# A change to a kernel

A Trainium2 kernel in raw Bass for eight cores. Each change is traced through the code before it is run; then its result is given, and at the end why.

## The inputs

From the reference program:

~~~python
D_MODEL = 1024
BATCH = 8
SEQ = 2048
DEPTH = 1
DEC_BATCH = 128
DEC_SEQ = 1
PAST_LEN = 16384
RET_HEADS = 4
RET_DK = 128
RET_DV = 256
RET_QK = RET_HEADS * RET_DK
RET_V = RET_HEADS * RET_DV
GDN_HEADS = 8
GDN_DK = 128
GDN_DV = 128
GDN_QK = GDN_HEADS * GDN_DK
GDN_V = GDN_HEADS * GDN_DV
CONV_W = 4
CONV_CH = 2 * GDN_QK + GDN_V
CHUNK = 64
N_MEM = 256
X_HEADS = 4
X_HD = D_MODEL // X_HEADS
D_FF = ((8 * D_MODEL + 3 * 256 - 1) // (3 * 256)) * 256
ROPE_BASE = 10000.0
EPS = 1e-6
IN_SIZES = (RET_QK, RET_QK, RET_V, RET_V, CONV_CH, GDN_V, GDN_HEADS, GDN_HEADS, D_MODEL, D_MODEL)
D_IN = RET_QK * 2 + RET_V * 2 + CONV_CH + GDN_V + 2 * GDN_HEADS + 2 * D_MODEL
def setup_inputs(seed: int = 0) -> dict:
    key = jax.random.key(seed)
    ks = jax.random.split(key, 40)
    f32 = jnp.float32
    L = DEPTH
    def nrm(k, shape, scale):
        return jax.random.normal(k, shape, f32) * scale
    def gain(k, shape):
        return 1.0 + 0.01 * jax.random.normal(k, shape, f32)
    dt = jnp.exp(jax.random.uniform(ks[0], (L, GDN_HEADS), f32, math.log(1e-3), math.log(1e-1)))
    dt_bias = dt + jnp.log(-jnp.expm1(-dt))
    a_log = jnp.log(jax.random.uniform(ks[1], (L, GDN_HEADS), f32, 1.0, 16.0))
    return {
        'x_prompt': nrm(ks[2], (BATCH, SEQ, D_MODEL), 1.0),
        'x_sample': nrm(ks[3], (DEC_BATCH, DEC_SEQ, D_MODEL), 1.0),
        'state_ret': nrm(ks[4], (L, DEC_BATCH, RET_HEADS, RET_DK, RET_DV), 0.1),
        'state_gdn': nrm(ks[5], (L, DEC_BATCH, GDN_HEADS, GDN_DK, GDN_DV), 0.1),
        'state_conv': nrm(ks[6], (L, DEC_BATCH, CONV_W - 1, CONV_CH), 1.0),
        'cache_mem_k': nrm(ks[7], (L, DEC_BATCH, N_MEM, X_HEADS, X_HD), 1.0),
        'cache_mem_v': nrm(ks[8], (L, DEC_BATCH, N_MEM, X_HEADS, X_HD), 1.0),
        'mem_prompt': nrm(ks[9], (BATCH, N_MEM, D_MODEL), 1.0),
        'norm_mix_g': gain(ks[10], (L, D_MODEL)),
        'w_in': nrm(ks[11], (L, D_MODEL, D_IN), D_MODEL ** -0.5),
        'ret_gn_g': gain(ks[12], (L, RET_V)),
        'w_branch_a': nrm(ks[13], (L, RET_V, D_MODEL), RET_V ** -0.5),
        'gdn_conv_w': nrm(ks[14], (L, CONV_W, CONV_CH), CONV_W ** -0.5),
        'gdn_a_log': a_log,
        'gdn_dt_bias': dt_bias,
        'gdn_norm_g': gain(ks[15], (L, GDN_DV)),
        'w_branch_b': nrm(ks[16], (L, GDN_V, D_MODEL), GDN_V ** -0.5),
        'w_out': nrm(ks[17], (L, D_MODEL, D_MODEL), D_MODEL ** -0.5),
        'norm_x_g': gain(ks[18], (L, D_MODEL)),
        'mem_norm_g': gain(ks[19], (L, D_MODEL)),
        'w_xq': nrm(ks[20], (L, D_MODEL, D_MODEL), D_MODEL ** -0.5),
        'w_xk': nrm(ks[21], (L, D_MODEL, D_MODEL), D_MODEL ** -0.5),
        'w_xv': nrm(ks[22], (L, D_MODEL, D_MODEL), D_MODEL ** -0.5),
        'w_xo': nrm(ks[23], (L, D_MODEL, D_MODEL), D_MODEL ** -0.5),
        'norm_ffn_g': gain(ks[24], (L, D_MODEL)),
        'w_gate': nrm(ks[25], (L, D_MODEL, D_FF), D_MODEL ** -0.5),
        'w_up': nrm(ks[26], (L, D_MODEL, D_FF), D_MODEL ** -0.5),
        'w_down': nrm(ks[27], (L, D_FF, D_MODEL), D_FF ** -0.5),
        'norm_final_g': gain(ks[28], (D_MODEL,)),
    }
~~~

## The kernel

This version passes the check below. Parts that the changes do not touch are left out, as marked.

~~~python
from contextlib import ExitStack
import math
import numpy as np
import concourse.bass as bass
import concourse.mybir as mybir
from concourse.bass_utils import run_bass_kernel_spmd
F32 = mybir.dt.float32
BF16 = mybir.dt.bfloat16
AF = mybir.ActivationFunctionType
ALU = mybir.AluOpType
AXX = mybir.AxisListType.X
NCORES = 8
# ... lines 13 to 16 left out
RH, RDK, RDV = 4, 128, 256
# ... lines 18 to 25 left out
NT = TB // 128
# ... lines 27 to 36 left out
    blk = lambda b: (idx[:, None] // b) == (idx[None, :] // b)
# ... lines 38 to 66 left out
WC = 256
NQ = 1024 // WC
CPT = WC // 128
# ... lines 70 to 112 left out
    def to(self, name, key, by=1):
        stage = STAGE.get(name, name)
        self.total[stage] = self.total.get(stage, 0) + by
        assert (name, key) not in self.values, (name, key)
        self.values[name, key] = self.total[stage]
        return self.sem(name), by
# ... lines 119 to 126 left out
    def bank(self, key):
        return self.noted("bank", key)
# ... lines 129 to 133 left out
    def wait_ge(self, name, key):
        v, stage = self.book.value(name, key), STAGE.get(name, name)
        if self.seen.get(stage, 0) < v:
            self.seen[stage] = v
            self.e.wait_ge(self.book.sem(name), v)
# ... lines 139 to 141 left out
    def take(self, key, n, name, free):
        while self.ring % n or (self.spare is not None and self.ring <= self.spare < self.ring + n):
            self.ring = (self.ring + 1) % 8
        b = self.ring
        for i in range(b, b + n):
            if i in self.held:
                self.wait_ge(*self.held[i])
            self.held[i] = (name, free)
        self.ring = (b + n) % 8
        self.book.note("bank", key, b)
        return b
def merge(*gens):
    gens = list(gens)
    while gens:
        for g in list(gens):
            try:
                next(g)
            except StopIteration:
                gens.remove(g)
def merge_with(fill, *gens):
    gens = list(gens)
    while gens:
        for i, g in enumerate(list(gens)):
            try:
                next(g)
            except StopIteration:
                gens.remove(g)
            if i == 0:
                next(fill, None)
        next(fill, None)
def weight_plan():
    full = lambda W: [(W, 0, 8, h * WC, WC) for h in range(NQ)]
    proj = [("w_in", 0, 8, c0, n) for _, c0, n, _ in PROJ_TILES]
# ... lines 175 to 177 left out
    post = full("w_out") + full("w_xq") + full("w_xo")
    for c0, n in FF_TILES:
        post += [("w_gate", 0, 8, c0, n), ("w_up", 0, 8, c0, n)]
    for h in range(NQ):
        post += [("w_down", r0, nk, h * WC, WC) for r0, nk in DOWN_PARTS]
    plan = full("w_xk") + full("w_xv") + full("w_xk") + proj + [("ph", n, 0, 0, 0) for n in range(1)] + branch
    for _ in range(NBLK - 1):
        plan += proj + post + branch
    return plan + post, len(proj), len(branch), len(post)
# ... lines 187 to 193 stand in the diff
    di = lambda name, shape: nc.dram_tensor(name, list(shape), F32, kind="ExternalInput").ap()
    do = lambda name, shape: nc.dram_tensor(name, list(shape), F32, kind="ExternalOutput").ap()
    xp = di("xp", [SEQ, D]); memp = di("memp", [NMEM, D])
    xs = di("xs", [NS, D]); sret = di("sret", [NS, RH, RDK, RDV]); sgdn = di("sgdn", [NS, GH, GDK, GDV])
    sconv = di("sconv", [NS, 3, CONV_CH]); cmk = di("cmk", [NS, NMEM, D]); cmv = di("cmv", [NS, NMEM, D])
# ... lines 199 to 211 left out
    with ExitStack() as es:
        K = Book(nc, es, first)
        space = [es, ""]
        sbt = lambda name, shape, dt=BF16: space[0].enter_context(nc.sbuf_tensor(name + space[1], list(shape), dt))
        PS = es.enter_context(nc.psum_tensor("PS", [128, 4096], F32))
        PSB = PS[:, :].bitcast(BF16)
        pb = lambda b, n=512, off=0: PS[:, b * 512 + off: b * 512 + off + n]
        pbb = lambda b, n=1024, off=0: PSB[:, b * 1024 + off: b * 1024 + off + n]
        h3 = lambda ap, i=128: ap.rearrange("p (h i) -> p h i", i=i)
# ... lines 221 to 235 left out
        for i, key in enumerate(plan):
# ... lines 237 to 240 left out
        for key, i in first_use.items():
# ... lines 242 to 306 left out
        def dve_norm_rows(E, P, n, xt):
            E.wait_ge("norm_sq", (n, P.nt - 1))
            E.e.tensor_scalar(out=P.sscol[0:P.tw, 0:P.nt], in0=P.sscol[0:P.tw, 0:P.nt], scalar1=1.0 / D, scalar2=EPS, op0=ALU.mult, op1=ALU.add).then_inc(*K.to("norm_ms", n))
# ... lines 310 to 312 left out
        def dve_norm_cols(E, P, n, gcol, dst, free):
            if free is not None:
                E.wait_ge(*free)
            for t in range(P.nt):
# ... lines 317 to 319 left out
                E.e.tensor_tensor(out=o, in0=pbb(b).rearrange("p (k i) -> p k i", i=128)[:, :, 0:P.tw],
                                  in1=gcol[:, 0:8].unsqueeze(2).to_broadcast([128, 8, P.tw]), op=ALU.mult).then_inc(*K.to("norm_T", (n, t)))
# ... lines 322 to 356 left out
        CINB = [sbt(f"CIN{i}", [128, 4 * (3 + TB)], F32) for i in range(2)]
        D1, GBm = [t[:, 0:1024] for t in CINB]
        CIN = [CINB[i // 4][:, (i % 4) * (3 + TB):(i % 4 + 1) * (3 + TB)] for i in range(8)]
        CEDGE = [t[:, :].rearrange("p (c t) -> p c t", t=3 + TB) for t in CINB]
        OG = sbt("OG", [128, 8 * TB], F32)
# ... lines 362 to 375 left out
        gsmT = [GS[:, t * 64:(t + 1) * 64] for t in range(NT)]
        GS3 = GS[:, :].rearrange("p (t c) -> p t c", c=64)
        N0 = [sbt(f"N0_{g}", [128, 512]) for g in range(2)]; N0T = [sbt(f"N0T_{g}", [128, 512]) for g in range(2)]
        WA = [sbt(f"WA_{g}", [128, 1024]) for g in range(2)]; WB = [sbt(f"WB_{g}", [128, 1024]) for g in range(2)]
# ... lines 380 to 388 stand in the diff
        RNS = [D1, GBm]
        wav = [WA[g][:, :].rearrange("p (h a i) -> p h a i", a=2, i=128) for g in range(2)]
        wbv = [WB[g][:, :].rearrange("p (h a i) -> p h a i", a=2, i=128) for g in range(2)]
        OR = ORX[:, 0:8 * TB]
# ... lines 393 to 402 left out
        tau_before = lambda blk, tau: (blk, tau - 1) if tau else (blk - 1, NT - 1)
        h4 = lambda ap: ap.rearrange("p (h a i) -> p h a i", a=2, i=128)
# ... lines 405 to 472 left out
        def act_sproj(E, kind, ncols, o):
            if kind in PJ_KINDS:
                key = pj_key(kind, o)
                E.wait_ge("mm", key)
                E.e.activation(out=pj_dst(kind, o, ncols), in_=pb(K.bank(key), ncols)[0:NS, :], func=AF.Copy).then_inc(*K.to("pj", key))
# ... lines 478 to 484 left out
        def dve_srope(E, kind, dst, scale):
# ... lines 486 to 495 left out
            for hf in range(2):
                E.wait_ge("s_rope", (kind, hf, 2))
                E.e.tensor_tensor(out=dst[hf], in0=dst[hf], in1=T1s[hf], op=ALU.add).then_inc(*K.to("s_rope", (kind, hf, 3)))
# ... lines 499 to 502 left out
        def dve_sprep(E):
            E.wait_ge("pj", pj_key("ba", 0))
            E.e.tensor_scalar(out=gs[:, 0:8], in0=BAs[:, 0:8], scalar1=-1.0, scalar2=None, op0=ALU.mult).then_inc(*K.to("s_dt", 0))
            E.e.tensor_tensor(out=gs[:, 8:16], in0=BAs[:, 8:16], in1=dtb_bc[0:NS, :], op=ALU.add).then_inc(*K.to("s_dt", 1))
# ... lines 507 to 553 left out
        def dve_sv(E):
# ... lines 555 to 559 left out
            for n in range(2):
                sl = slice(n * 512, (n + 1) * 512)
# ... lines 562 to 567 left out
        def act_sprep(E):
# ... lines 569 to 592 left out
            E.e.activation(out=EGB, in_=pb(K.bank("egb"), 128), func=AF.Copy).then_inc(*K.to("s_egb", 0))
            E.wait_ge("s_tr", "kTr")
            E.e.activation(out=kTr, in_=pb(K.bank(("st", "kTr")), 64), func=AF.Copy).then_inc(*K.to("s_fm", "kTr"))
# ... lines 596 to 665 left out
        def pe_smix(E):
            for s in range(NS + 1):
                b = s - 1
                if b >= 0:
                    E.wait_ge("s_srb", b); E.wait_ge("s_fm", "qTr")
                    bb = E.take(("sbo", b), 1, "s_or", b)
# ... lines 672 to 685 left out
                if b < NS:
                    E.wait_ge("s_v3", 3); E.wait_ge("s_bv3", 3); E.wait_ge("s_split", ("bv", 1, 4))
                    ba = E.take(("sra", b), 2, "s_sr", (b, RH - 1))
# ... lines 689 to 693 left out
                    for h in range(GH):
                        o = PS[:, bk * 512 + h * 128: bk * 512 + (h + 1) * 128]
                        E.e.matmul(o, lhsT=kTs[:, h * NS + b:h * NS + b + 1].to_broadcast([128, 128]), rhs=SGin[b % 3][:, h * 128:(h + 1) * 128], start=True, stop=False)
# ... lines 697 to 700 left out
        def dve_smix(E):
            for s in range(NS + 1):
                yield
                yield
                b = s
                if b < NS:
                    S, ba = SRin[b % 3], K.bank(("sra", b))
                    E.wait_ge("s_a", b); E.wait_ge("s_srp", (b, RH - 1)); E.wait_ge("s_fm", "kTr")
                    for h in range(RH):
                        sl = slice(h * 256, (h + 1) * 256)
                        E.e.scalar_tensor_tensor(out=S[:, sl], in0=PS[:, ba * 512 + h * 256: ba * 512 + (h + 1) * 256], scalar=kTr[:, h * NS + b:h * NS + b + 1], in1=S[:, sl],
                                                 op0=ALU.mult, op1=ALU.add).then_inc(*K.to("s_sr", (b, h)))
                yield
                if b < NS:
                    S, bk = SGin[b % 3], K.bank(("sgk", b))
                    E.wait_ge("s_k", b); E.wait_ge("s_sgp", (b, GH - 1))
                    for h in range(GH):
                        sl = slice(h * 128, (h + 1) * 128)
                        E.e.scalar_tensor_tensor(out=S[:, sl], in0=PS[:, bk * 512 + h * 128: bk * 512 + (h + 1) * 128], scalar=kTg[:, h * NS + b:h * NS + b + 1], in1=S[:, sl],
                                                 op0=ALU.mult, op1=ALU.add).then_inc(*K.to("s_sg", (b, h)))
                yield
        def act_smix(E):
            for s in range(NS + 1):
                b = s - 1
                if b >= 0:
                    E.wait_ge("s_sg", (b, GH - 1))
                    if b == 0:
# ... lines 728 to 730 left out
                    E.e.activation(out=SGob, in_=SGin[b % 3], func=AF.Copy).then_inc(*K.to("s_sgb", b))
                    E.wait_ge("s_b", b)
                    E.e.activation(out=hb(OR_s[:, :])[:, :, b], in_=pb(K.bank(("sbo", b)), 8), func=AF.Copy).then_inc(*K.to("s_or", b))
                yield
                if b >= 0:
                    E.wait_ge("s_o", b)
                    E.e.activation(out=hb(OG_s[:, :])[:, :, b], in_=pb(K.bank(("sgo", b)), 8), func=AF.Copy).then_inc(*K.to("s_og", b))
                b = s
                if b < NS:
                    S = SRin[b % 3]
                    E.wait_ge(f"s_ret_in{b % 3}", b)
                    for h in range(RH):
                        sl = slice(h * 256, (h + 1) * 256)
                        E.e.activation(out=S[:, sl], in_=S[:, sl], func=AF.Copy, scale=float(_GAM[h])).then_inc(*K.to("s_srp", (b, h)))
                yield
                if b < NS:
                    S = SGin[b % 3]
                    E.wait_ge("s_k", b)
                    for h in range(GH):
                        sl = slice(h * 128, (h + 1) * 128)
                        E.e.activation(out=S[:, sl], in_=S[:, sl], func=AF.Copy, scale=EGB[:, b * 8 + h:b * 8 + h + 1]).then_inc(*K.to("s_sgp", (b, h)))
                yield
                if b < NS:
# ... lines 754 to 758 left out
                    E.e.activation(out=SRob, in_=SRin[b % 3], func=AF.Copy).then_inc(*K.to("s_srb", b))
                yield
        def act_snorm(E):
            E.wait_ge("s_og", NS - 1); E.wait_ge("s_or", NS - 1); E.wait_ge("mm", (SB, "gb", 7))
            E.e.activation(out=Q.MRG[:, :], in_=OG_s[:, :], func=AF.Square).then_inc(*K.to("rn_sq", SB))
            E.e.activation(out=Q.ORg[:, :], in_=OR_s[:, :], func=AF.Copy).then_inc(*K.to("gn_b", SB))
# ... lines 765 to 772 left out
            E.e.activation(out=OG_s[:, 0:64], in_=pb(b, 64, 128), func=AF.Copy).then_inc(*K.to("gn_mu", SB))
# ... lines 774 to 790 left out
        def dve_snorm(E):
# ... lines 792 to 800 left out
            E.e.scalar_tensor_tensor(out=var, in0=var, scalar=-1.0, in1=pb(K.bank("snorm"), 64, 192), op0=ALU.mult, op1=ALU.add).then_inc(*K.to("gn_var", SB))
# ... lines 802 to 808 left out
            E.e.tensor_tensor(out=hb(OR_s[:, :]), in0=hb(OR_s[:, :]), in1=ggn_c[:, 0:8].unsqueeze(2).to_broadcast([128, 8, NS]), op=ALU.mult).then_inc(*K.to("gn_o", (SB, 2)))
# ... lines 810 to 836 left out
        def act_sxattn(E, b):
# ... lines 838 to 840 left out
            for n in range(4):
                E.e.activation(out=Vcb[:, n * 512:(n + 1) * 512], in_=Vc[n], func=AF.Copy).then_inc(*K.to("s_vcb", (b, n)))
# ... lines 843 to 902 left out
        mo = [OG[:, i * WC:(i + 1) * WC] for i in range(4)]
# ... lines 904 to 1189 left out
        def pe_ret(E, blk):
            for tau in range(NT):
# ... lines 1192 to 1204 left out
                for hp in range(2):
# ... lines 1206 to 1208 left out
                    if (blk, tau) != (0, 0):
                        E.wait_ge("ret_sb", (tau_before(blk, tau), 1))
# ... lines 1211 to 1229 left out
        def dve_ret(E, blk):
            for tau in range(NT):
# ... lines 1232 to 1234 left out
                if key != (0, 0):
                    E.wait_ge("ret_omm", (tau_before(*key), 1))
# ... lines 1237 to 1239 left out
                if key != (0, 0):
                    E.wait_ge("ret_smm", (tau_before(*key), 1))
# ... lines 1242 to 1245 left out
                for hp in range(2):
                    yield
                    E.wait_ge("ret_smm", (key, hp))
                    if key != (0, 0):
                        E.wait_ge("ret_sb", (tau_before(*key), hp))
                    for hh in range(2):
                        h = hp * 2 + hh
                        E.e.scalar_tensor_tensor(out=SR[:, h * RDV:(h + 1) * RDV], in0=SR[:, h * RDV:(h + 1) * RDV], scalar=float(_GAM[h] ** 128),
                                                 in1=pb(K.bank(("rs", key, hp)), 256, hh * 256), op0=ALU.mult, op1=ALU.add).then_inc(*K.to("ret_s", (key, hp, hh)))
            yield
        def act_ret(E, blk):
            for tau in range(NT):
# ... lines 1258 to 1260 left out
                for hp in range(2):
# ... lines 1262 to 1270 left out
                    E.e.activation(out=dst, in_=o, func=AF.Copy).then_inc(*K.to("ret_of", (key, hp)))
                    E.e.activation(out=cols(OGg), in_=o, func=AF.Copy).then_inc(*K.to("ret_ob", (key, hp)))
                    E.e.activation(out=cols(ORg), in_=o, func=AF.Square).then_inc(*K.to("ret_o", (key, hp)))
                for hp in range(2):
# ... lines 1275 to 1277 left out
                    E.e.activation(out=SRb[:, hp * 512:(hp + 1) * 512], in_=SR[:, hp * 512:(hp + 1) * 512], func=AF.Copy).then_inc(*K.to("ret_sb", (key, hp)))
            yield
        def dve_setup(E, blk, tau):
            gsm, key, c0 = gsmT[tau], (blk, tau), tau * 128
            before = tau_before(blk, tau) if key != (0, 0) else None
            E.wait_ge("sm_nc", blk)
            if before:
                E.wait_ge("n0", (before, 1))
            if tau == 0 and blk:
                E.wait_ge("rn_o", (blk - 1, 1))
            E.e.tensor_tensor(out=h3(GBm[:, :]), in0=tri_f[:, :].unsqueeze(1).to_broadcast([128, 8, 128]),
                              in1=gsm[:, 8:16].unsqueeze(2).to_broadcast([128, 8, 128]), op=ALU.mult).then_inc(*K.to("su_g2", key))
            yield
            E.wait_ge("su_egc", key)
            if before:
                E.wait_ge("ptg", (before, 1))
            b = K.bank(("su", key))
            E.e.tensor_tensor(out=h3(D1[:, :]), in0=h3(PS[:, b * 512: b * 512 + 1024]), in1=mincl[:, :].unsqueeze(1).to_broadcast([128, 8, 128]),
                              op=ALU.add).then_inc(*K.to("su_dm", key))
            yield
            E.wait_ge("l2_n", (blk, 0))
            if blk or tau > 1:
                bb, bt = divmod(blk * NT + tau - 2, NT)
                E.wait_ge("rec_mm", ((bb, bt), 1))
# ... lines 1302 to 1306 left out
            E.e.scalar_tensor_tensor(out=h3(GBm[:, :]), in0=h3(D1[:, :]), scalar=-1.0, in1=gsm[:, 0:8].unsqueeze(2).to_broadcast([128, 8, 128]),
# ... lines 1308 to 1310 left out
        def pe_setup(E, blk, tau):
# ... lines 1312 to 1317 left out
            yield
            yield
            yield
            yield
# ... lines 1322 to 1328 stand in the diff
            E.e.activation(out=GBm, in_=PS[:, b * 512: b * 512 + 1024], func=AF.Exp).then_inc(*K.to("su_egc", key))
            yield
            E.wait_ge("su_dm", key)
            for h in range(GH):
                E.e.activation(out=D1[:, h * 128:(h + 1) * 128], in_=D1[:, h * 128:(h + 1) * 128], func=AF.Exp,
                               bias=gsm[:, 16 + h:17 + h]).then_inc(*K.to("su_ex", key if h == GH - 1 else (key, h)))
            yield
# ... lines 1336 to 1346 stand in the diff
            E.wait_ge("l2_n", (blk, 0)); E.wait_ge("l2_n", (blk, 8)); E.wait_ge("qkv", (blk, 23))
            bk = E.take(("kk", key), 1, "n0", key); bqk = E.take(("qk", key), 1, "ptg", key); bt = E.take(("kt", key), 1, "vtg", key)
            for hh in range(4):
                h = g * 4 + hh
                ks = GK[:, h * TB + c0: h * TB + c0 + 128]
                E.e.matmul(pb(bk, 128, hh * 128), lhsT=ks, rhs=ks, start=True, stop=True)
                E.e.matmul(pb(bqk, 128, hh * 128), lhsT=ks, rhs=GQ[:, h * TB + c0: h * TB + c0 + 128], start=True, stop=True)
                E.e.transpose(pbb(bt, 128, hh * 128), ks, ident_b[:])
                ins = E.e.transpose(pbb(bt, 128, 512 + hh * 128), GV[:, h * TB + c0: h * TB + c0 + 128], ident_b[:])
# ... lines 1356 to 1359 left out
            for hh in range(4):
                ins = E.e.transpose(pbb(b, 128, hh * 128), N0[g][:, hh * 128:(hh + 1) * 128], ident_b[:])
            ins.then_inc(*K.to("n0t_mm", key))
            for l in range(4):
                yield
                if l == 0:
                    E.wait_ge("wa", (key, 1)); E.wait_ge("wb", (key, 1))
                else:
                    E.wait_ge("lv_cb", (key, l - 1))
# ... lines 1369 to 1381 stand in the diff
                yield
                if l == 0:
                    E.wait_ge("lv_a", (key, 3)); E.wait_ge("lv_b", (key, 3)); E.wait_ge("mo", (key, 2))
                else:
                    E.wait_ge("x_a", (key, l - 1)); E.wait_ge("x_b", (key, l - 1))
                b1 = E.take(("v1", key, l), 1, "v1", (key, l))
                b2 = None if last else E.take(("v2", key, l), 1, "v2", (key, l))
                for hh in range(4):
                    ins = E.e.matmul(pb(b1, 128, hh * 128), lhsT=MO[g][l][:, hh * 128:(hh + 1) * 128], rhs=WA[g][:, hh * 256 + 128: hh * 256 + 256], start=True, stop=True)
                    if not last:
                        ins = E.e.matmul(pb(b2, 128, hh * 128), lhsT=MOT[g][l][:, hh * 128:(hh + 1) * 128], rhs=WB[g][:, hh * 256 + 128: hh * 256 + 256], start=True, stop=True)
# ... lines 1393 to 1395 left out
                if not last:
                    E.wait_ge("v2", (key, l))
                b3 = E.take(("x1", key, l), 1, "ttf" if last else "x_a", key if last else (key, l))
                b4 = None if last else E.take(("x2", key, l), 1, "x_b", (key, l))
                for hh in range(4):
                    ins = E.e.matmul(pb(b3, 128, hh * 128), lhsT=WB[g][:, hh * 256 + 128: hh * 256 + 256], rhs=V1s[g][:, hh * 128:(hh + 1) * 128], start=True, stop=True)
                    if not last:
                        ins = E.e.matmul(pb(b4, 128, hh * 128), lhsT=WA[g][:, hh * 256 + 128: hh * 256 + 256], rhs=V2s[g][:, hh * 128:(hh + 1) * 128], start=True, stop=True)
                ins.then_inc(*K.to("x_mm", (key, l)))
        def dve_chain(E, blk, tau, g):
            key = ((blk, tau), g)
            gsm, sl = gsmT[tau], slice(g * 512, (g + 1) * 512)
            before = (tau_before(blk, tau), g) if (blk, tau) != (0, 0) else None
            m16b = m16[:, :].unsqueeze(1).to_broadcast([128, 4, 128])
            idb4 = ident_b[:, :].unsqueeze(1).to_broadcast([128, 4, 128])
            yield
# ... lines 1412 to 1421 stand in the diff
            E.e.tensor_tensor(out=wav[g][:, :, 0, :], in0=h3(N0[g][:, :]), in1=m16b, op=ALU.mult).then_inc(*K.to("wa", (key, 0)))
            E.wait_ge("wa", (key, 0))
            E.e.tensor_tensor(out=wav[g][:, :, 1, :], in0=wav[g][:, :, 0, :], in1=idb4, op=ALU.add).then_inc(*K.to("wa", (key, 1)))
            E.wait_ge("n0t", key)
            E.e.tensor_tensor(out=wbv[g][:, :, 0, :], in0=h3(N0T[g][:, :]), in1=m16b, op=ALU.mult).then_inc(*K.to("wb", (key, 0)))
            E.wait_ge("wb", (key, 0))
            E.e.tensor_tensor(out=wbv[g][:, :, 1, :], in0=wbv[g][:, :, 0, :], in1=idb4, op=ALU.add).then_inc(*K.to("wb", (key, 1)))
            for l in range(4):
                yield
                if l == 0:
                    if before:
                        E.wait_ge("v_mm", (before, 2))
                    for m in range(3):
                        mk = moff[:, m * 128:(m + 1) * 128].unsqueeze(1).to_broadcast([128, 4, 128])
                        if m < 2:
# ... lines 1437 to 1447 stand in the diff
                E.wait_ge("x_mm", (key, l))
                if l == 2:
                    if before:
                        E.wait_ge("vn_mm", before)
                    E.e.tensor_tensor(out=h3(TTf[:, sl]), in0=wav[g][:, :, 1, :], in1=h3(pb(K.bank(("x1", key, l)))), op=ALU.subtract).then_inc(*K.to("ttf", key))
                else:
                    E.e.tensor_tensor(out=wav[g][:, :, 1, :], in0=wav[g][:, :, 1, :], in1=h3(pb(K.bank(("x1", key, l)))), op=ALU.subtract).then_inc(*K.to("x_a", (key, l)))
                    E.e.tensor_tensor(out=wbv[g][:, :, 1, :], in0=wbv[g][:, :, 1, :], in1=h3(pb(K.bank(("x2", key, l)))), op=ALU.subtract).then_inc(*K.to("x_b", (key, l)))
        def act_chain(E, blk, tau, g):
            key, sl = ((blk, tau), g), slice(g * 512, (g + 1) * 512)
# ... lines 1458 to 1466 stand in the diff
                E.wait_ge("mo", (before, 2))
            E.e.activation(out=N0T[g][:, :], in_=pbb(K.bank(("nt", key)), 512), func=AF.Copy).then_inc(*K.to("n0t", key))
            for l in range(4):
# ... lines 1470 to 1486 stand in the diff
                E.e.activation(out=V1s[g][:, :], in_=pb(K.bank(("v1", key, l))), func=AF.Copy).then_inc(*K.to("v1", (key, l)))
                if l < 2:
                    E.e.activation(out=V2s[g][:, :], in_=pb(K.bank(("v2", key, l))), func=AF.Copy).then_inc(*K.to("v2", (key, l)))
                yield
        def pe_rec(E, blk, tau, g):
            c0, key, QTd = tau * 128, ((blk, tau), g), QTdT[tau % 2]
            yield
            if (blk, tau) != (0, 0):
                E.wait_ge("sgb", (tau_before(blk, tau), g))
            b = E.take(("ks", key), 1, "rt0", key)
            for hh in range(4):
                h = g * 4 + hh
                ins = E.e.matmul(pb(b, 128, hh * 128), lhsT=GK[:, h * TB + c0: h * TB + c0 + 128], rhs=SGb[:, h * 128:(h + 1) * 128], start=True, stop=True)
            ins.then_inc(*K.to("ks_mm", key))
            yield
            E.wait_ge("ttf", key); E.wait_ge("rtl", key)
            b = E.take(("vn", key), 1, "vnw", key)
            for hh in range(4):
                h = g * 4 + hh
                ins = E.e.matmul(pb(b, 128, hh * 128), lhsT=TTf[:, h * 128:(h + 1) * 128], rhs=rtl[:, h * 128:(h + 1) * 128], start=True, stop=True)
            ins.then_inc(*K.to("vn_mm", key))
            yield
            E.wait_ge("vnw", key); E.wait_ge("qtd", (blk, tau))
            b3 = E.take(("go", key), 1, "og", key); b4 = E.take(("gs", key), 1, "sgu", key)
            for hh in range(4):
# ... lines 1512 to 1519 stand in the diff
            yield
            E.wait_ge("ks_mm", key)
# ... lines 1522 to 1528 stand in the diff
                              op=ALU.mult).then_inc(*K.to("vnw", key))
            yield
            if (blk, tau) != (0, 0):
                E.wait_ge("sgb", (tau_before(blk, tau), g))
            E.wait_ge("su_gl", (blk, tau))
            E.e.tensor_tensor(out=h3(SG[:, sl]), in0=h3(SG[:, sl]), in1=gsm[:, 40 + g * 4:44 + g * 4].unsqueeze(2).to_broadcast([128, 4, 128]),
                              op=ALU.mult).then_inc(*K.to("sgm", key))
            E.wait_ge("rec_mm", key); E.wait_ge("sgm", key)
            E.e.tensor_tensor(out=SG[:, sl], in0=SG[:, sl], in1=pb(K.bank(("gs", key))), op=ALU.add).then_inc(*K.to("sgu", key))
        def act_rec(E, blk, tau, g):
            key, sl = ((blk, tau), g), slice(g * 512, (g + 1) * 512)
            yield
            yield
            yield
            dst = OG[:, g * 4 * TB:(g + 1) * 4 * TB].rearrange("p (h t) -> p h t", t=TB)[:, :, tau * 128:(tau + 1) * 128]
            E.wait_ge("rec_mm", key); E.wait_ge("l2_n", (blk, 8))
            E.e.activation(out=dst, in_=pb(K.bank(("go", key))).rearrange("p (h t) -> p h t", t=128), func=AF.Copy).then_inc(*K.to("og", key))
# ... lines 1546 to 1556 stand in the diff
            for hf in range(2):
                E.wait_ge("og", ((blk, NT - 1), hf)); E.wait_ge("gn_mm", (blk, 1))
                E.e.activation(out=OGg[:, hf * 1024:(hf + 1) * 1024], in_=OG[:, hf * 1024:(hf + 1) * 1024], func=AF.Square).then_inc(*K.to("rn_sq", (blk, hf)))
            for hf in range(2):
                b = K.bank(("rn", blk, hf))
                E.wait_ge("rn_mm", (blk, hf)); E.wait_ge("gn_o", (blk, 1, 1))
                E.e.activation(out=RNS[hf], in_=PS[:, b * 512: b * 512 + 1024], func=AF.Ln, scale=1.0 / GDV, bias=epsc[:, 1:2]).then_inc(*K.to("rn_ln", (blk, hf)))
# ... lines 1564 to 1567 left out
        def pe_rn(E, blk):
            for hf in range(2):
                E.wait_ge("rn_sq", (blk, hf))
                b = E.take(("rn", blk, hf), 2, "rn_ln", (blk, hf))
                for h in range(4):
                    ins = E.e.matmul(PS[:, b * 512 + h * TB: b * 512 + (h + 1) * TB], lhsT=ones_b[:], rhs=OGg[:, (hf * 4 + h) * TB:(hf * 4 + h + 1) * TB], start=True, stop=True)
# ... lines 1574 to 1576 left out
        def dve_rn(E, blk):
            yield
            for hf in range(2):
                sl = slice(hf * 1024, (hf + 1) * 1024)
                E.wait_ge("rn_rs", (blk, hf))
                E.e.scalar_tensor_tensor(out=RNS[hf], in0=OG[:, sl], scalar=ggdn_c[:, 0:1], in1=RNS[hf], op0=ALU.mult, op1=ALU.mult).then_inc(*K.to("rn_b", (blk, hf)))
                E.wait_ge("rn_b", (blk, hf)); E.wait_ge("gate", (blk, "z", 7))
                E.e.tensor_tensor(out=OGg[:, sl], in0=RNS[hf], in1=Z[:, sl], op=ALU.mult).then_inc(*K.to("rn_o", (blk, hf)))
# ... lines 1585 to 1602 left out
        def act_gn(E, blk):
            for _ in range(GN_TURN):
                yield
            for hf in range(2):
                key = (blk, hf)
                E.wait_ge("gn_mm", key)
                if hf == 0:
                    E.wait_ge("n0", ((blk, NT - 1), 1)); E.wait_ge("ptg", ((blk, NT - 1), 1)); E.wait_ge("ktg", ((blk, NT - 1), 1))
                E.e.activation(out=D1[:, hf * 512:(hf + 1) * 512], in_=pb(K.bank(("gm", key))), func=AF.Copy).then_inc(*K.to("gn_mu", key))
# ... lines 1612 to 1619 left out
        def dve_gn(E, blk):
            for _ in range(GN_TURN):
                yield
            for hf in range(2):
# ... lines 1624 to 1628 left out
                E.e.tensor_tensor(out=var, in0=D1[:, hf * 512:(hf + 1) * 512], in1=D1[:, hf * 512:(hf + 1) * 512], op=ALU.mult).then_inc(*K.to("gn_m2", key))
                E.wait_ge("gn_m2", key)
                E.e.scalar_tensor_tensor(out=var, in0=var, scalar=-1.0, in1=pb(K.bank(("gq", key))), op0=ALU.mult, op1=ALU.add).then_inc(*K.to("gn_var", key))
# ... lines 1632 to 1638 left out
        def dve_gn_apply(E, blk, hf):
# ... lines 1640 to 1643 left out
            E.e.tensor_tensor(out=or4, in0=or4, in1=rep(D1), op=ALU.subtract).then_inc(*K.to("gn_o", (blk, hf, 0)))
# ... lines 1645 to 1707 left out
        def pe_branches(E, P, blk, R=None):
# ... lines 1709 to 1723 left out
        def dve_branches(E, P, blk, R=None):
# ... lines 1725 to 1746 left out
        def pe_post(E, P, blk, RX=None, RF=None):
# ... lines 1748 to 1759 left out
            for h in range(NQ):
                i, t = pe_w(E)
                for j in range(CPT):
                    last = j == CPT - 1
# ... lines 1764 to 1780 left out
            for c0, ncols in FF_TILES:
                ig, tg = pe_w(E)
                iu, tu = pe_w(E)
                for j in range(ncols // 128):
                    last = j == ncols // 128 - 1
# ... lines 1786 to 1796 left out
        def pe_rows(E, P, blk, what, src, R):
            srcs = {"MF": lambda T: T.MF, "OX": lambda T: T.OX}[src]
            for h in range(NQ):
                i, t = pe_w(E)
                for tau in range(P.nt):
                    last = tau == P.nt - 1
# ... lines 1803 to 1824 left out
        def act_post(E, P, blk, RX=None, RF=None):
# ... lines 1826 to 1891 left out
        def dve_post(E, P, blk, RX=None, RF=None):
# ... lines 1893 to 1943 left out
        def pe_all(E):
# ... lines 1945 to 1949 left out
            for blk in range(NBLK):
                pe_proj(E, blk)
                post = pe_post(E, P, blk - 1, *rides(blk - 1)) if blk else pe_smix(E)
# ... lines 1953 to 1959 left out
        def act_all(E):
# ... lines 1961 to 1964 left out
            for blk in range(NBLK):
                act_proj(E, blk)
                post = act_post(E, P, blk - 1, *rides(blk - 1)) if blk else act_smix(E)
# ... lines 1968 to 1973 left out
        def dve_all(E):
# ... lines 1975 to 1978 left out
            for blk in range(NBLK):
                dve_proj(E, blk)
                post = dve_post(E, P, blk - 1, *rides(blk - 1)) if blk else dve_smix(E)
# ... lines 1982 to 2066 left out
        with nc.Block() as block:
            @block.tensor
            def _(e):
                run("pe", e, pe_all)
            @block.scalar
            def _(e):
                run("act", e, act_all)
            @block.vector
            def _(e):
                run("dve", e, dve_all)
            @block.gpsimd
            def _(e):
                run("pool", e, pool_all)
            @block.sync
            def _(e):
# ... lines 2082 to 2085 left out
def _prep_inputs(inputs):
# ... lines 2087 to 2097 left out
    for c in range(NCORES):
        m = dict(common)
        sl = slice(c * NS, (c + 1) * NS)
# ... lines 2101 to 2120 left out
~~~

## The check

Each version is built for the chip and then run in the instruction-level simulator with its race detector on. The run must end, and the outputs must be finite and agree with the reference within bounds. A version can fail by a data race, a semaphore race, a deadlock, NaN or inf, wrong values, a read of memory that it has not written, or a refusal by the build. The simulator fills memory that was never written with NaN and refuses most reads of bytes that still belong to an earlier tile.

## Change 1, to the kernel above

~~~diff
--- before.py
+++ after.py
@@ -187,7 +187,7 @@
 def build_program():
     first = None
     for _ in range(2):
-        nc = bass.Bass("TRN2", target_bir_lowering=False)
+        nc = bass.Bass("TRN2", target_bir_lowering=False, dynamic_dma_scratch_size=8192)
         first = write_program(nc, first)
     return nc
 def write_program(nc, first):
@@ -380,9 +380,10 @@
         MO = [[sbt(f"MO{l}_{g}", [128, 512]) for l in range(3)] for g in range(2)]
         MOT = [[sbt(f"MOT{l}_{g}", [128, 512]) for l in range(2)] for g in range(2)]
         V1s, V2s = N0, N0T
-        TTf = sbt("TTf", [128, 1024]); PTg = sbt("PTg", [128, 1024])
+        TTf = sbt("TTf", [128, 1024]); PTgT = [sbt(f"PTg{i}", [128, 1024]) for i in range(2)]
         QTdT = [sbt(f"QTd{i}", [128, 1024]) for i in range(2)]
-        KtG = sbt("KtG", [128, 1024]); VtG = sbt("VtG", [128, 1024])
+        KtGT = [sbt(f"KtG{i}", [128, 1024]) for i in range(2)]; VtGT = [sbt(f"VtG{i}", [128, 1024]) for i in range(2)]
+        PTg, KtG, VtG = PTgT[0], KtGT[0], VtGT[0]
         rtl = sbt("rtl", [128, 1024]); vnw = sbt("vnw", [128, 1024])
         PTr = sbt("PTr", [128, 512]); KtR = sbt("KtR", [128, 512])
         tmpb = [PTr[:, 0:TB], PTr[:, TB:2 * TB], KtR[:, 0:TB], KtR[:, TB:2 * TB]]
@@ -1322,7 +1323,6 @@
             yield
         def act_setup(E, blk, tau):
             gsm, key = gsmT[tau], (blk, tau)
-            before = tau_before(blk, tau) if key != (0, 0) else None
             b = K.bank(("su", key))
             yield
             E.wait_ge("su_mm", key)
@@ -1336,11 +1336,14 @@
             E.wait_ge("su_ex", key)
             E.e.activation(out=gsm[:, 32:40], in_=h3(D1[:, :])[:, :, 127], func=AF.Copy).then_inc(*K.to("su_kd", key))
             yield
-            if before:
-                E.wait_ge("sgm", (before, 1))
+            if blk:
+                E.wait_ge("sgm", ((blk - 1, tau), 1))
             E.e.activation(out=gsm[:, 40:48], in_=h3(GBm[:, :])[:, :, 127], func=AF.Copy).then_inc(*K.to("su_gl", key))
             yield
             yield
+        def lv_half(key, l, a):
+            b = K.bank(key) * 512
+            return h4(PS[:, b:b + 1024])[:, :, a, :] if l in (1, 2) else h3(PS[:, b:b + 512])
         def pe_chain(E, blk, tau, g):
             c0, key = tau * 128, ((blk, tau), g)
             yield
@@ -1369,13 +1372,14 @@
                     if l > 1:
                         E.wait_ge("lv_b", (key, l - 1))
                 lo, hi = ((0, 128), (0, 256), (0, 256), (128, 256))[l]
-                ba = E.take(("la", key, l), 2, "lv_ca" if l < 3 else "lv_a", (key, l))
-                bb = E.take(("lb", key, l), 2, "lv_cb" if l < 3 else "lv_b", (key, l))
+                n = hi - lo
+                ba = E.take(("la", key, l), n // 128, "lv_ca" if l < 3 else "lv_a", (key, l))
+                bb = E.take(("lb", key, l), n // 128, "lv_cb" if l < 3 else "lv_b", (key, l))
                 for hh in range(4):
                     wa = WA[g][:, hh * 256: hh * 256 + 256]
                     wb = WB[g][:, hh * 256: hh * 256 + 256]
-                    E.e.matmul(PS[:, ba * 512 + hh * 256 + lo: ba * 512 + hh * 256 + hi], lhsT=wb[:, 0:128], rhs=wa[:, lo:hi], start=True, stop=True)
-                    ins = E.e.matmul(PS[:, bb * 512 + hh * 256 + lo: bb * 512 + hh * 256 + hi], lhsT=wa[:, 0:128], rhs=wb[:, lo:hi], start=True, stop=True)
+                    E.e.matmul(PS[:, ba * 512 + hh * n: ba * 512 + (hh + 1) * n], lhsT=wb[:, 0:128], rhs=wa[:, lo:hi], start=True, stop=True)
+                    ins = E.e.matmul(PS[:, bb * 512 + hh * n: bb * 512 + (hh + 1) * n], lhsT=wa[:, 0:128], rhs=wb[:, lo:hi], start=True, stop=True)
                 ins.then_inc(*K.to("lv_mm", (key, l)))
             for l in range(3):
                 last = l == 2
@@ -1412,10 +1416,12 @@
             E.wait_ge("kk_mm", key)
             E.wait_ge("su_gb", (blk, tau)); E.wait_ge("su_kd", (blk, tau))
             if before:
-                E.wait_ge("mo", (before, 2)); E.wait_ge("rec_mm", before)
+                E.wait_ge("mo", (before, 2))
+            if blk:
+                E.wait_ge("rec_mm", ((blk - 1, tau), g))
             E.e.tensor_tensor(out=N0[g][:, :], in0=pb(K.bank(("kk", key))), in1=GBm[:, sl], op=ALU.mult).then_inc(*K.to("n0", key))
-            E.e.tensor_tensor(out=PTg[:, sl], in0=pb(K.bank(("qk", key))), in1=D1[:, sl], op=ALU.mult).then_inc(*K.to("ptg", key))
-            E.e.tensor_tensor(out=h3(KtG[:, sl]), in0=h3(pbb(K.bank(("kt", key)), 512)), in1=gsm[:, 32 + g * 4:36 + g * 4].unsqueeze(2).to_broadcast([128, 4, 128]),
+            E.e.tensor_tensor(out=PTgT[tau][:, sl], in0=pb(K.bank(("qk", key))), in1=D1[:, sl], op=ALU.mult).then_inc(*K.to("ptg", key))
+            E.e.tensor_tensor(out=h3(KtGT[tau][:, sl]), in0=h3(pbb(K.bank(("kt", key)), 512)), in1=gsm[:, 32 + g * 4:36 + g * 4].unsqueeze(2).to_broadcast([128, 4, 128]),
                               op=ALU.mult).then_inc(*K.to("ktg", key))
             yield
             E.wait_ge("n0", key)
@@ -1437,11 +1443,10 @@
                             E.e.tensor_tensor(out=h3(MOT[g][m][:, :]), in0=h3(N0[g][:, :]), in1=mk, op=ALU.mult).then_inc(*K.to("mo", (key, m, "t")))
                         E.e.tensor_tensor(out=h3(MO[g][m][:, :]), in0=h3(N0T[g][:, :]), in1=mk, op=ALU.mult).then_inc(*K.to("mo", (key, m)))
                     continue
-                pva = h4(PS[:, K.bank(("la", key, l)) * 512: K.bank(("la", key, l)) * 512 + 1024])
-                pvb = h4(PS[:, K.bank(("lb", key, l)) * 512: K.bank(("lb", key, l)) * 512 + 1024])
+                pva, pvb = lv_half(("la", key, l), l, 1), lv_half(("lb", key, l), l, 1)
                 E.wait_ge("lv_mm", (key, l))
-                E.e.tensor_tensor(out=wav[g][:, :, 1, :], in0=pva[:, :, 1, :], in1=wav[g][:, :, 1, :], op=ALU.add).then_inc(*K.to("lv_a", (key, l)))
-                E.e.tensor_tensor(out=wbv[g][:, :, 1, :], in0=pvb[:, :, 1, :], in1=wbv[g][:, :, 1, :], op=ALU.add).then_inc(*K.to("lv_b", (key, l)))
+                E.e.tensor_tensor(out=wav[g][:, :, 1, :], in0=pva, in1=wav[g][:, :, 1, :], op=ALU.add).then_inc(*K.to("lv_a", (key, l)))
+                E.e.tensor_tensor(out=wbv[g][:, :, 1, :], in0=pvb, in1=wbv[g][:, :, 1, :], op=ALU.add).then_inc(*K.to("lv_b", (key, l)))
             for l in range(3):
                 yield
                 yield
@@ -1458,9 +1463,9 @@
             before = (tau_before(blk, tau), g) if (blk, tau) != (0, 0) else None
             yield
             E.wait_ge("ktg", key)
-            if before:
-                E.wait_ge("rtl", before)
-            E.e.activation(out=VtG[:, sl], in_=pbb(K.bank(("kt", key)), 512, 512), func=AF.Copy).then_inc(*K.to("vtg", key))
+            if blk:
+                E.wait_ge("rtl", ((blk - 1, tau), g))
+            E.e.activation(out=VtGT[tau][:, sl], in_=pbb(K.bank(("kt", key)), 512, 512), func=AF.Copy).then_inc(*K.to("vtg", key))
             yield
             E.wait_ge("n0t_mm", key)
             if before:
@@ -1470,17 +1475,16 @@
                 yield
                 if l == 3:
                     continue
-                pva = h4(PS[:, K.bank(("la", key, l)) * 512: K.bank(("la", key, l)) * 512 + 1024])
-                pvb = h4(PS[:, K.bank(("lb", key, l)) * 512: K.bank(("lb", key, l)) * 512 + 1024])
+                pva, pvb = lv_half(("la", key, l), l, 0), lv_half(("lb", key, l), l, 0)
                 E.wait_ge("lv_mm", (key, l))
                 if l:
                     E.wait_ge("lv_a", (key, l))
                 else:
                     E.wait_ge("wa", (key, 1)); E.wait_ge("wb", (key, 1))
-                E.e.activation(out=wav[g][:, :, 0, :], in_=pva[:, :, 0, :], func=AF.Copy).then_inc(*K.to("lv_ca", (key, l)))
+                E.e.activation(out=wav[g][:, :, 0, :], in_=pva, func=AF.Copy).then_inc(*K.to("lv_ca", (key, l)))
                 if l:
                     E.wait_ge("lv_b", (key, l))
-                E.e.activation(out=wbv[g][:, :, 0, :], in_=pvb[:, :, 0, :], func=AF.Copy).then_inc(*K.to("lv_cb", (key, l)))
+                E.e.activation(out=wbv[g][:, :, 0, :], in_=pvb, func=AF.Copy).then_inc(*K.to("lv_cb", (key, l)))
             for l in range(3):
                 yield
                 E.wait_ge("v_mm", (key, l))
@@ -1512,8 +1516,8 @@
                 h = g * 4 + hh
                 o = pb(b3, 128, hh * 128)
                 E.e.matmul(o, lhsT=SGb[:, h * 128:(h + 1) * 128], rhs=QTd[:, h * 128:(h + 1) * 128], start=True, stop=False)
-                E.e.matmul(o, lhsT=vnw[:, h * 128:(h + 1) * 128], rhs=PTg[:, h * 128:(h + 1) * 128], start=False, stop=True)
-                ins = E.e.matmul(pb(b4, 128, hh * 128), lhsT=KtG[:, h * 128:(h + 1) * 128], rhs=vnw[:, h * 128:(h + 1) * 128], start=True, stop=True)
+                E.e.matmul(o, lhsT=vnw[:, h * 128:(h + 1) * 128], rhs=PTgT[tau][:, h * 128:(h + 1) * 128], start=False, stop=True)
+                ins = E.e.matmul(pb(b4, 128, hh * 128), lhsT=KtGT[tau][:, h * 128:(h + 1) * 128], rhs=vnw[:, h * 128:(h + 1) * 128], start=True, stop=True)
             ins.then_inc(*K.to("rec_mm", key))
         def dve_rec(E, blk, tau, g):
             key, gsm, sl = ((blk, tau), g), gsmT[tau], slice(g * 512, (g + 1) * 512)
@@ -1522,7 +1526,7 @@
             E.e.tensor_tensor(out=h3(rtl[:, sl]), in0=h3(pb(K.bank(("ks", key)))), in1=gsm[:, 24 + g * 4:28 + g * 4].unsqueeze(2).to_broadcast([128, 4, 128]),
                               op=ALU.mult).then_inc(*K.to("rt0", key))
             E.wait_ge("rt0", key); E.wait_ge("vtg", key)
-            E.e.tensor_tensor(out=rtl[:, sl], in0=rtl[:, sl], in1=VtG[:, sl], op=ALU.add).then_inc(*K.to("rtl", key))
+            E.e.tensor_tensor(out=rtl[:, sl], in0=rtl[:, sl], in1=VtGT[tau][:, sl], op=ALU.add).then_inc(*K.to("rtl", key))
             yield
             E.wait_ge("vn_mm", key)
             E.e.tensor_tensor(out=h3(vnw[:, sl]), in0=h3(pb(K.bank(("vn", key)))), in1=gsm[:, g * 4:g * 4 + 4].unsqueeze(2).to_broadcast([128, 4, 128]),
@@ -1546,11 +1550,11 @@
             E.wait_ge("sgu", key)
             E.e.activation(out=SGb[:, sl], in_=SG[:, sl], func=AF.Copy).then_inc(*K.to("sgb", key))
         def mixers(E, blk, ret, setup, chain, rec, gn, rn, post, snorm):
-            r = ret(E, blk)
+            r, last = ret(E, blk), NT - 1
             merge_with(post, setup(E, blk, 0), *([snorm(E)] if blk == S_NORM else []))
-            for tau in range(NT):
-                merge_with(post, chain(E, blk, tau, 0), chain(E, blk, tau, 1), r, *([gn(E, blk)] if tau == NT - 1 else []))
-                merge_with(post, *([setup(E, blk, tau + 1)] if tau + 1 < NT else []), rec(E, blk, tau, 0), rec(E, blk, tau, 1))
+            merge_with(post, chain(E, blk, 0, 0), chain(E, blk, 0, 1), r, setup(E, blk, last))
+            merge_with(post, chain(E, blk, last, 0), chain(E, blk, last, 1), rec(E, blk, 0, 0), rec(E, blk, 0, 1), r, gn(E, blk))
+            merge_with(post, rec(E, blk, last, 0), rec(E, blk, last, 1))
             merge_with(post, r, rn(E, blk))
             merge(post)
         def act_rn(E, blk):
~~~

### Trace

1. Hunks, in order.
- `build_program`: `dynamic_dma_scratch_size=8192`.
- Buffers: `PTg`, `KtG`, `VtG` become pairs of [128,1024] bf16; the old names alias element 0.
- `act_setup`: drops `before`; the wait in front of `su_gl` becomes `sgm ((blk-1, tau), 1)`, under `if blk`. New `lv_half`.
- `pe_chain`: `la`/`lb` take `n // 128` banks, with outputs packed at `hh * n`.
- `dve_chain`: the `rec_mm` wait moves back one block; writes go to `PTgT[tau]` and `KtGT[tau]`; `pva`/`pvb` come from `lv_half`.
- `act_chain`: `VtGT[tau]`, `rtl` of `blk-1`, `lv_half`.
- `pe_rec`, `dve_rec`: read the `[tau]` buffers.
- `mixers`: the tau loop becomes explicit phases. `setup(last)` runs beside `chain(0)`, and `rec(0)` beside `chain(last)`.

2. Sizes. `mo` slices `OG` of width `8 * TB`, and `dve_rn` walks `OG` in two halves of 1024, so TB = 256, NT = 2 and `last` = 1. Indices 0 and 1 fit the pairs. Growth is 3 × 2048 = 6144 bytes per partition. The scratch argument is lowered to 8192, against the 16 KiB per-partition carveout that the Trainium skill's SBUF page gives. The full total cannot be formed from the printed lines, and nothing printed shows an overflow.

3. `la`/`lb` packing. For l = 0, n = 128: four outputs at `hh*128` fill one bank, and `lv_half` returns `h3(PS[:, b:b+512])`, shape [128,4,128]. Only ACT reads it, since DVE does `continue` at l = 0. For l = 1 and 2, n = 256: two banks, outputs at 0, 256, 512, 768, none crossing a bank edge, and `h4` selects `a`. For l = 3, n = 128: the right operand is `wa[:, 128:256]`, one bank, read by DVE only, while ACT does `continue`. Shapes match `wav[g][:, :, a, :]`.

4. Are the banks released after both readers? At l = 1 and 2 ACT waits `lv_a` before the copy that raises `lv_ca`, and `lv_b` before `lv_cb`; those are the release names. At l = 3 the release names are `lv_a`/`lv_b`, and at l = 0 only ACT reads. The reuse wait in `take` therefore covers DVE as well.

5. Doubled buffers. In the printed lines `PTgT[tau]` and `KtGT[tau]` were last read by the PE in `rec(blk-1, tau, g)`, and the new wait is `rec_mm ((blk-1, tau), g)`. In the printed lines `VtGT[tau]` was last read by the add that raises `rtl`, and ACT waits `rtl ((blk-1, tau), g)`. Each reader uses the same tau as its writer. Block 0 has no earlier reader among these functions.

6. `gsm[:, 40:48]` belongs to `gsmT[tau]`, and the printed reader is the `sgm` instruction of the same tau. The preceding reader is block `blk-1`, which the new wait names. The shortened wait is enough for these columns.

7. The new phase order needs a run by rounds. `merge_with` advances each generator once per round, in list order. In the second phase the list is `chain(0,0)`, `chain(0,1)`, `r`, `setup(blk, 1)`. Under the old order, `setup(tau + 1)` began only in the merge after both chains of tau had finished. The question is whether the first waits of `setup(1)` name increments that its own engine has already issued.

8. DVE, block 0, round 1. `dve_chain(0,0,0)` sets names and reaches its first `yield`, just above `E.wait_ge("kk_mm", key)`; nothing is issued. `dve_chain(0,0,1)` does the same. `r` advances its retention work. Then `dve_setup(0, 1)` starts. It has no leading `yield`: it runs `E.wait_ge("sm_nc", blk)`, computes `before = tau_before(0, 1) = (0, 0)`, and executes `if before: E.wait_ge("n0", (before, 1))`.

9. Who raises `n0` for `((0, 0), 1)`? The line is in `dve_chain`: `E.e.tensor_tensor(out=N0[g][:, :], ...).then_inc(*K.to("n0", key))`, with g = 1. It stands after that chain's first `yield`, so it is emitted in round 2, later than the wait in the same DVE stream.

10. Could the wait be skipped or met otherwise? `wait_ge` emits unless `self.seen` for the stage already has the value. `to` assigns `self.total[stage]` after adding this increment, so the value counts the increment itself. The only printed increment of that key is the DVE one, and the key may be recorded only once (`assert (name, key) not in self.values`). No earlier DVE wait can have seen that value, because in block 0 no wait on it precedes. A stage shared with other names, in the unseen `STAGE`, would still give a value that includes this increment, and the later ones on DVE stand behind the wait.

11. Can DVE pass the wait, or take round 2 first? The wait and the instruction are in one engine's program; the Trainium skill states that each engine has its own instruction stream and program counter, and that VectorE's queue is strict FIFO. The `post` filler adds instructions between, and reorders nothing. DVE therefore stops at `n0`, with `n0` for both groups of tau 0 behind the stop.

12. What the others do: the PE issues `kk_mm` for tau 0, then needs `n0` for the transposes that lead to `n0t_mm`, and stops. ACT stops at `ktg` in `act_chain` round 2, since `ktg` also follows on DVE. No engine can raise the missing count. Every block repeats the pattern, but block 0 already stops.

13. Would the next wait in `dve_setup` have been sound? The `ptg (before, 1)` wait falls in round 2, and `setup` stands after `chain(0,1)` in the list, so `ptg` is already issued by then. Only the round-1 wait is on the wrong side. The removed `sgm (before, 1)` wait on ACT would have been another cycle, and the diff took that one out; the `n0` wait in `dve_setup` has no hunk.

14. Remaining overlap: `rec(0)` beside `chain(1)` uses `rtl`, `vnw` and `TTf`. `TTf` for tau 1 is rewritten behind `vn_mm` of `before`. DVE reaches that at round 13, while `pe_rec` issues `vn_mm` in an early round. This part shows no printed fault.

15. Weighing: packing, releases and doubled buffers close on printed lines. The wait on `n0 ((blk, 0), 1)` placed ahead of its own producer on VectorE does not close, and it is certain on every schedule. The forecast is that the run stops in block 0 with VectorE waiting on its own later increment, found as a deadlock.

Verdict before the run: it deadlocks (chance of passing: 4 in 100).

### Result

The version deadlocked.

~~~text
DeadlockException: Deadlock detected!
simulate(): machine quiescent with 5 timeline(s) still parked — deadlock:
  Core 0: DVE waits for an instruction of its own.
  Core 0: DVE is stuck at I-29665 (EventSemaphore, just before kernel.py:1289): chain_dve (Sem148) is 0 and must be >= 4. DVE I-29679 (TensorTensor, kernel.py:1422) would add 1, but comes 14 instructions after this wait, on the same engine; 735 more instructions would add to it.
  Core 0: SP is stuck at I-36901 (EventSemaphore, just before kernel.py:666): s_mix_dve (Sem142) is 40 and must be >= 48. DVE I-29669 (TensorScalarPtr, kernel.py:720) would add 1, but comes 4 instructions after I-29665, where DVE is stuck; 151 more instructions would add to it.
  Core 0: ACT is stuck at I-23694 (EventSemaphore, just before kernel.py:1468): chain_dve (Sem148) is 0 and must be >= 3. DVE I-29679 (TensorTensor, kernel.py:1422) would add 1, but comes 14 instructions after I-29665, where DVE is stuck; 735 more instructions would add to it.
  Core 0: PL is stuck at I-36334 (EventSemaphore, just before kernel.py:256): s_mix_dve (Sem142) is 40 and must be >= 48. DVE I-29669 (TensorScalarPtr, kernel.py:720) would add 1, but comes 4 instructions after I-29665, where DVE is stuck; 151 more instructions would add to it.
  Core 0: PE is stuck at I-1818 (EventSemaphore, just before kernel.py:1355): s_mix_dve (Sem142) is 40 and must be >= 48. DVE I-29669 (TensorScalarPtr, kernel.py:720) would add 1, but comes 4 instructions after I-29665, where DVE is stuck; 151 more instructions would add to it.
~~~

## Trying a fix

Steps 8 to 11 found it: the DVE wait before line 1289 for chain_dve (Sem148) >= 4 is `n0` of `((0, 0), 1)`, raised behind it in `dve_chain` (1422 names its group). `setup(blk, last)` must start one round later, on every engine, behind both chains.

~~~diff
--- before.py
+++ after.py
@@ -1551,7 +1551,10 @@
             E.e.activation(out=SGb[:, sl], in_=SG[:, sl], func=AF.Copy).then_inc(*K.to("sgb", key))
         def mixers(E, blk, ret, setup, chain, rec, gn, rn, post, snorm):
+            def later(g):
+                yield
+                yield from g
             r, last = ret(E, blk), NT - 1
             merge_with(post, setup(E, blk, 0), *([snorm(E)] if blk == S_NORM else []))
-            merge_with(post, chain(E, blk, 0, 0), chain(E, blk, 0, 1), r, setup(E, blk, last))
+            merge_with(post, chain(E, blk, 0, 0), chain(E, blk, 0, 1), r, later(setup(E, blk, last)))
             merge_with(post, chain(E, blk, last, 0), chain(E, blk, last, 1), rec(E, blk, 0, 0), rec(E, blk, 0, 1), r, gn(E, blk))
             merge_with(post, rec(E, blk, last, 0), rec(E, blk, last, 1))
~~~

Round 2 issues `n0` and `ptg` of both groups before `su_g2`; the equal shift keeps the setup's PE, ACT and DVE steps aligned. `GBm` and `D1` are rewritten only behind their readers, and no memory is added. The risks are the left-out lines of `dve_setup` and `pe_setup`, whose yields likely match those of ACT, the bank ring shared with `post`, and the first run of `rec(0)` beside `chain(last)`. Passing is more likely than not. Chance of passing: 76 in 100.

The patched version passed the check.

The run confirms that starting the setup one round later, on every engine, removes the deadlock; the patched version was not run on a chip. It cures the fault and delays the setup by one round. The forecast's alignment rested on left-out yields, a guess that the run did not contradict. "1422 names its group" is false: both groups' `n0` come from that line, I-29679 is group 0's, and the count of 4 points to group 1.

## Why change 1 failed

A wait that needs an increment which only a later instruction of the same engine's program can give can never be met. The rule comes from the code, which emits one DVE program, and from the Trainium skill's statement that VectorE's queue is strict FIFO. Before the change `setup(E, blk, tau + 1)` began in the merge after both chains, so `n0` was already emitted. A chip would hang too.

The trace in hindsight. Steps 7 to 11 decided it, and the message confirms them.

Step 12 is false in part: "the PE issues `kk_mm` for tau 0, then needs `n0`". PE is stuck earlier, in front of group 1's first `kk` matmul, likely on a bank release inside `take`: it waits for `s_mix_dve`, because instructions of the filler `dve_smix` also stand behind the DVE stop. The step's claim that ACT stops at `ktg` holds.

The space doubt of step 2 is settled for the build, since the version ran. Step 10 left `STAGE` open; the message shows that `n0` counts on the shared `chain_dve`, and the argument survives that. Step 14 was untested by the failing run; the patched version keeps `rec(0)` beside `chain(1)` with no delay and passes, which bears it out.

To carry over. When generators that emit one engine's program are merged in a new order, list for each wait the round in which the same engine emits its increment, starting with generators that wait before their first `yield`. Then follow the waits on other engines' increments in the same way, since a cycle may also run through two engines, as step 13 shows for the old `sgm` wait. Include the filler's instructions, because other engines may wait for those.
